# A change to a kernel

A Trainium2 kernel in raw Bass. Each change is traced through the code before it is run; then its result is given, and at the end why.

## The inputs

From the reference program:

~~~python
D_MODEL = 1024
BATCH = 1
SEQ = 1024
DEPTH = 2
DEC_BATCH = 1
DEC_SEQ = 32
PAST_LEN = 1024
CHUNK = 64
N_META = 16
Q_BLOCK = 128
GROUP_W = D_MODEL // 4
D_MIX = 4 * GROUP_W
H_A = 4
DK_A = GROUP_W // H_A
DV_A = GROUP_W // H_A
H_B = 4
HD_B = GROUP_W // H_B
FOX_BIAS_MEAN = 2.0
H_C = 4
HD_C = GROUP_W // H_C
H_IDX = 8
D_IDX = 32
TOP_K_MAX = 256
IDX_SCALE = (H_IDX * D_IDX) ** -0.5
H_D = 4
HD_D = GROUP_W // H_D
ROPE_BASE = 10000.0
EPS = 1e-6
SPLIT_SIZES = (
    GROUP_W, GROUP_W, GROUP_W, GROUP_W,
    GROUP_W, GROUP_W, GROUP_W, H_B, GROUP_W,
    GROUP_W, HD_C, HD_C, GROUP_W, H_IDX * D_IDX, D_IDX, H_IDX,
    GROUP_W, GROUP_W, GROUP_W, GROUP_W,
)
N_IN = sum(SPLIT_SIZES)
kernel_name = 'hymba_hgrn2_fox_dsa_retnet_stream'
_drawn_inputs = setup_inputs
def setup_inputs(seed: int = 0) -> dict:
    key = jax.random.key(seed)
    ks = jax.random.split(key, 17)
    nrm = lambda k, s, scale=1.0: jax.random.normal(k, s, jnp.float32) * scale
    return {
        'x_prompt': nrm(ks[0], (BATCH, SEQ, D_MODEL)),
        'x_sample': nrm(ks[1], (DEC_BATCH, DEC_SEQ, D_MODEL)),
        'state_hgrn': nrm(ks[2], (DEPTH, DEC_BATCH, H_A, DK_A, DV_A), 0.5),
        'cache_fox_k': nrm(ks[3], (DEPTH, DEC_BATCH, PAST_LEN, H_B, HD_B)),
        'cache_fox_v': nrm(ks[4], (DEPTH, DEC_BATCH, PAST_LEN, H_B, HD_B)),
        'cache_fox_logf': jax.nn.log_sigmoid(FOX_BIAS_MEAN + nrm(ks[5], (DEPTH, DEC_BATCH, PAST_LEN, H_B))),
        'cache_dsa_k': nrm(ks[6], (DEPTH, DEC_BATCH, PAST_LEN, HD_C)),
        'cache_dsa_v': nrm(ks[7], (DEPTH, DEC_BATCH, PAST_LEN, HD_C)),
        'cache_dsa_idx_k': nrm(ks[8], (DEPTH, DEC_BATCH, PAST_LEN, D_IDX)),
        'state_ret': nrm(ks[9], (DEPTH, DEC_BATCH, H_D, HD_D, HD_D), 0.5),
        'meta_tokens': nrm(ks[10], (N_META, D_MODEL)),
        'w_in': nrm(ks[11], (DEPTH, D_MODEL, N_IN), D_MODEL ** -0.5),
        'w_out': nrm(ks[12], (DEPTH, D_MIX, D_MODEL), D_MIX ** -0.5),
        'fox_bias': FOX_BIAS_MEAN + nrm(ks[13], (DEPTH, H_B), 0.5),
        'hgrn_lb': nrm(ks[14], (DEPTH, H_A * DK_A), 0.5),
        'norm_pre': 1.0 + nrm(ks[15], (DEPTH, D_MODEL), 0.05),
        'norm_post': 1.0 + nrm(ks[16], (DEPTH, D_MODEL), 0.05),
    }
def setup_inputs(seed=0):
    import zlib
    import numpy as np
    out = dict(_drawn_inputs(seed))
    spreads = {}
    factors = {}
    for name, (base, spread) in spreads.items():
        noise = np.random.default_rng([zlib.crc32(name.encode()), seed]).standard_normal(out[name].shape)
        drawn = base * np.exp(spread * noise) if base else spread * noise
        out[name] = __import__('jax').numpy.asarray(drawn.astype(out[name].dtype))
    for name, factor in factors.items():
        out[name] = (out[name] * factor).astype(out[name].dtype)
    return out
~~~

## The kernel

This version passes the check below. Parts that the changes do not touch are left out, as marked.

~~~python
from contextlib import ExitStack
import numpy as np
import concourse.bass as bass
from concourse import mybir
F32, BF16, U8, I32 = mybir.dt.float32, mybir.dt.bfloat16, mybir.dt.uint8, mybir.dt.int32
ALU = mybir.AluOpType
ACT = mybir.ActivationFunctionType
X = mybir.AxisListType.X
P = 128
D, DEPTH, SEQ, NS, META, PAST = 1024, 2, 1024, 32, 16, 1024
H, HD = 4, 64
NI, DI = 8, 32
# ... lines 13 to 15 left out
NT = 1 + SEQ // P
CH = D // P
HALF = 64
SMETA = HALF - META
NCACHE = PAST // P
N_IN = 4012
AQ, AF, AI, AG, BQ, BK, BV, BF, BG = 0, 256, 512, 768, 1024, 1280, 1536, 1792, 1796
CQ, CK, CV, CG, CIQ, CIK, CIW, DQ, DK, DV, DG = 2052, 2308, 2372, 2436, 2692, 2948, 2980, 2988, 3244, 3500, 3756
GROUPS = [(CIQ, DQ)] + [(c, min(c + 512, CIQ)) for c in range(BQ, CIQ, 512)] + [(c, c + 512) for c in (*range(0, BQ, 512), *range(DQ, N_IN, 512))]
NG = len(GROUPS)
# ... lines 26 to 30 left out
def constants():
# ... lines 32 to 52 left out
    rows = np.zeros((P, NT))
# ... lines 54 to 74 left out
    c0 = np.arange(HALF)
# ... lines 76 to 88 left out
    def pack(parts, dtype):
        at, where, cols = 0, {}, []
# ... lines 91 to 104 left out
def encoder(nc, ins, outs, cf_d, cb_d, cm_d, cf_at, cb_at, cm_at):
    (x_prompt, x_sample, state_hgrn, cache_fox_k, cache_fox_v, cache_fox_logf, cache_dsa_k, cache_dsa_v,
     cache_dsa_idx_k, state_ret, meta_tokens, w_in, w_out, fox_bias, hgrn_lb, norm_pre, norm_post) = ins
# ... lines 108 to 110 left out
    prj_d = nc.dram_tensor("projected", (NT * P, N_IN), F32, kind="Internal").ap()
    res_t = res_d.rearrange("(t p) n -> t p n", p=P)
    prj_t = prj_d.rearrange("(t p) n -> p t n", p=P)
    ctx = ExitStack()
    with ctx:
        def sb(name, shape, dt=F32):
            return ctx.enter_context(nc.sbuf_tensor(name, shape, dt))
        all_sems = []
        def sem(name):
# ... lines 120 to 125 stand in the diff
        def C(name):
            return cf[:, slice(*cf_at[name])]
        def CB(name):
            return cb[:, slice(*cb_at[name])]
        wring = sb("wring", [P, 2 * CH * 512])
        xnT_arena = sb("xnT_arena", [P, CH * NT * P])
# ... lines 132 to 142 left out
        ARENA = 21900
        arena = sb("arena", [P, ARENA])
        xnT = xnT_arena[:, :].rearrange("p (c n) -> p c n", c=CH)
        def carve(base, size):
            at = [0]
# ... lines 148 to 158 left out
        cut = carve(arena, ARENA)
        WMAX = width(NT - 1)
        UNITS = ["s"] + list(range(2, NT))
        uw = {"s": SW, **{t: width(t) for t in range(2, NT)}}
        score = {u: cut([uw[u]]) for u in UNITS}
# ... lines 164 to 174 left out
        idxc = cut([NCACHE, DI])
        ca = carve(xnT_arena, CH * NT * P)
        foxKT = ca([H, WMAX])
        foxV = ca([NT, H * HD])
        ptile = [ca([NT * P]) for _ in range(2)]
        pbuf = relu
        cn = carve(arena[:, sum(uw.values()) + 2 * WMAX:], ARENA - sum(uw.values()) - 2 * WMAX)
        dsaKT = cn([WMAX])
# ... lines 183 to 189 stand in the diff
        lf_all = cn([NT, H])
        lf_t1 = cn([NT, H])
        lf_t2 = cn([NT, H])
        lfc = cn([NCACHE, H])
        negc = cn([NCACHE + 1 + NT, H])
        run_c = cn([NCACHE + 1, H])
        run_p = cn([NT, H])
# ... lines 197 to 238 left out
        ps = ctx.enter_context(nc.psum_tensor("ps", [P, 8 * 512], F32))
# ... lines 240 to 242 left out
        jobs = [(g, t) for g in range(NG) for t in T_all]
        IJ = [(u, h) for u in UNITS for h in range(NI)]
        tile_of = lambda u: 0 if u == "s" else u
        AU = [(m, u) for m in ("fox", "dsa") for u in ["s"] + T_all]
        AJ = [(m, u, h) for m, u in AU for h in ([0] if u == "s" else range(H))]
        KS = {(m, u): ([(m, u, j) for j in range(NCACHE + 1)] if u == "s" else [(m, u, 0)]) for m, u in AU}
        KSL = [k for mu in AU for k in KS[mu]]
        FKS = [k for k in KSL if k[0] == "fox"]
# ... lines 251 to 253 left out
        ld_w = [sem(f"ld_w{i}") for i in range(2)]
        ld_w_slot, ld_w_at = ring(list(range(NG)) + ["out"], len(ld_w))
# ... lines 256 to 260 left out
        p_mm, p_mm_at = sem("p_mm"), steps(jobs)
        p_ev, p_ev_at = sem("p_ev"), steps(jobs)
        st_out = [sem(f"st_out{i}") for i in range(4)]
        st_out_slot, st_out_at = ring([j for j in jobs if j[0] > 0], len(st_out))
        IT = [("c", 0), ("c", 1), ("k", 0), ("k", 1), ("k", 2)] + [("q", u) for u in UNITS]
# ... lines 266 to 270 left out
        i_relu, i_relu_at = sem("i_relu"), steps(IJ)
        i_acc, i_acc_at = sem("i_acc"), steps(IJ)
        pen_done, pen_done_at = sem("pen_done"), steps(UNITS)
        lf_min, lf_ln, lf_ready, lf_sums, lf_negc = (sem(n) for n in ("lf_min", "lf_ln", "lf_ready", "lf_sums", "lf_negc"))
# ... lines 275 to 281 stand in the diff
        lb_diff, lb_exp = sem("lb_diff"), sem("lb_exp")
        ld_q = [sem(f"ld_q{i}") for i in range(2)]
        ld_q_slot, ld_q_at = ring(AU, len(ld_q))
        ka_ready, ka_ready_at = sem("ka_ready"), steps(["ones"] + FKS)
        def pieces_of(mu):
            m, u = mu
            if u == "s":
                return [(PAST, NS, 512 - NS)] + [(j * P, P, 512 + j * P) for j in range(NCACHE)]
            return [(0, HALF, 512 - HALF)] + [(HALF + P * j, P, 512 + P * j) for j in range(u)]
        def span(mu):
            cols = [(c, w) for _, w, c in pieces_of(mu)]
            return min(c for c, _ in cols), max(c + n for c, n in cols)
        def pt_groups(mu):
            ch = pieces_of(mu)
# ... lines 296 to 315 stand in the diff
        a_teA, a_teA_at = sem("a_teA"), steps([a for a in AT if evac_of[a] == "A"])
        a_teD, a_teD_at = sem("a_teD"), steps([a for a in AT if evac_of[a] == "D"])
        a_sc, a_sc_at = sem("a_sc"), steps(AJ)
        a_max, a_max_at = sem("a_max"), steps(AJ)
# ... lines 320 to 328 stand in the diff
        ld_res = [sem(f"ld_res{i}") for i in range(3)]
        ld_res_slot, ld_res_at = ring(T_all, len(ld_res))
        LEV = [(t, j) for t in T_all for j in (["ret", 0] + list(range(1, 6 if t == 0 else 8)))]
        EXPS = [k for k in LEV if k[1] not in ("ret", 0)]
        def pair(k):
            return 2 - 2 * ([j for t, j in LEV if t == k[0]].index(k[1]) % 2)
# ... lines 335 to 378 left out
        with nc.Block() as block:
            @block.sync
            def _(sp):
# ... lines 382 to 385 left out
                sp.dma_start(res_d[0:NS], x_sample[0]).then_inc(ld_init, 16)
# ... lines 387 to 389 left out
                sp.dma_start(res_d[NS:SMETA], arena[0:SMETA - NS, 0:D]).then_inc(ld_init, 16)
# ... lines 391 to 394 left out
            def _(dve):
# ... lines 396 to 402 left out
        with nc.Fori(0, DEPTH) as layer:
            at_layer = bass.ds(layer, 1)
            with nc.Block() as block:
                @block.sync
                def _(sp):
                    def per_layer(src, n):
                        return src[at_layer].broadcast_to([P, n])
                    def w_group(g):
                        a, b = GROUPS[g]
                        dst = wring[:, CH * 512 * (g % 2):CH * 512 * (g % 2) + CH * (b - a)].rearrange("p (c n) -> p c n", c=CH)
                        sp.dma_start(dst, w_in[at_layer, :, a:b].rearrange("o (c p) n -> p (o c) n", p=P)).then_inc(ld_w[ld_w_slot[g]], 16)
# ... lines 414 to 422 left out
                    sp.dma_start(idxc, cache_dsa_idx_k[at_layer, 0].rearrange("o (j p) d -> p (o j) d", p=P)).then_inc(ld_layer, 16)
# ... lines 424 to 427 left out
                    for g in range(2, G_ATT + 2):
                        sp.wait_ge(p_mm, p_mm_at[(g - 2, NT - 1)])
# ... lines 430 to 438 left out
                    sp.dma_start(lfc, cache_fox_logf[at_layer, 0].rearrange("o (j p) h -> p (o j) h", p=P)).then_inc(ld_fox, 16)
                    sp.dma_start(dsaKV, prj_t[:, :, CK:CK + 2 * HD]).then_inc(ld_dsa, 16)
                    sp.dma_start(dsaKc, cache_dsa_k[at_layer, 0].rearrange("o (j p) d -> p (o j) d", p=P)).then_inc(ld_dsa, 16)
                    sp.dma_start(dsaVc, cache_dsa_v[at_layer, 0].rearrange("o (j p) d -> p (o j) d", p=P)).then_inc(ld_dsa, 16)
# ... lines 443 to 472 stand in the diff
                            sp.wait_ge(a_tr, a_tr_at[("q",) + AU[n - 2]])
# ... lines 474 to 482 stand in the diff
                        shape = "o t h d -> (o t) (h d)" if n == 256 else "o t d -> (o t) d"
                        op, os_ = out_p[at_layer, 0].rearrange(shape), out_s[at_layer, 0].rearrange(shape)
                        sp.dma_start(op[0:META], prj_d[SMETA:HALF, col:col + n]).then_inc(st_misc, 16)
                        sp.dma_start(op[META:], prj_d[P:, col:col + n]).then_inc(st_misc, 16)
                        sp.dma_start(os_, prj_d[0:NS, col:col + n]).then_inc(st_misc, 16)
                        misc += 48
                    for s in range(4):
                        keys = [j for j in jobs if j[0] > 0 and st_out_slot[j] == s]
                        sp.wait_ge(st_out[s], st_out_at[keys[-1]])
                    sp.wait_ge(attend_end["A"], 1)
                    sp.wait_ge(attend_end["D"], 1)
                    sp.wait_ge(attend_end["P"], 1)
                    for s, src in ((s_hgrn, state_hgrn), (s_ret, state_ret)):
                        for e in range(2):
                            sp.dma_start(s[e * HD:(e + 1) * HD, 0, :, :],
                                         src[at_layer, 0].rearrange("o (g e) k v -> e k (o g) v", e=2)[e]).then_inc(st_init, 16)
                    def mix_loads(t):
# ... lines 500 to 503 left out
                        sp.dma_start(LA[t % 3], prj_d[r, 0:768].rearrange("p (a n) -> p a n", a=3)).then_inc(ld_mix[ld_mix_slot[t]], 16)
                        sp.dma_start(LD[t % 3], prj_d[r, DQ:DQ + 768].rearrange("p (a n) -> p a n", a=3)).then_inc(ld_mix[ld_mix_slot[t]], 16)
                        for i, col in enumerate((AG, BG, CG, DG)):
                            sp.dma_start(LG[t % 3][:, i, :], prj_d[r, col:col + 256]).then_inc(ld_mix[ld_mix_slot[t]], 16)
# ... lines 508 to 539 left out
                def _(pe):
                    mm, tr = nc.tensor.matmul, nc.tensor.transpose
# ... lines 542 to 551 left out
                    def project(g, t, free):
                        a, b = GROUPS[g]
                        k = jobs.index((g, t))
                        if t == 0:
                            pe.wait_ge(ld_w[ld_w_slot[g]], ld_w_at[g])
# ... lines 557 to 562 left out
                        o.then_inc(p_mm, 1)
# ... lines 564 to 567 left out
                    def index_turn(n):
                        what, i = IT[n]
# ... lines 570 to 574 left out
                                o = tr(bank(b, P * g, P), idxtok[:, tile_of(i), g * P:(g + 1) * P], C("ident"))
# ... lines 576 to 582 left out
                    for n, (u, h) in enumerate(IJ):
# ... lines 584 to 589 left out
                        rows = NS if u == "s" else P
# ... lines 591 to 597 left out
                    def forget_sums():
# ... lines 599 to 606 left out
                        mm(sums(NCACHE, 1, NS), C("sum1")[:, 0:NS], run_c[:, NCACHE], start=False, stop=True)
                        mm(sums(NCACHE + 1, 1), C("tri0"), lf_all[:, 0, :], start=True, stop=True)
                        mm(sums(NCACHE + 2, NT - 1), C("tri1"), flat(lf_all[:, 1:]), start=True, stop=False)
                        o = mm(sums(NCACHE + 2, NT - 1), C("sum1"), flat(run_p[:, 1:]), start=False, stop=True)
                        o.then_inc(lf_sums, 1)
                    for k in range(NT, len(jobs)):
                        project(*jobs[k], jobs[k - 6] if k >= NT + 6 else None)
# ... lines 614 to 637 stand in the diff
                                pe.wait_ge(ld_dsa, 48)
# ... lines 639 to 651 stand in the diff
                        if h == 0:
                            pe.wait_ge(a_teA, a_teA_at[("q",) + mu])
# ... lines 654 to 660 stand in the diff
                        for key, w, col in sorted(pieces_of(mu)):
                            col += base
                            if runs and runs[-1][0] + runs[-1][1] == key and runs[-1][2] + runs[-1][1] == col and col % 512:
                                runs[-1][1] += w
                            else:
                                runs.append([key, w, col])
                        for key, w, col in runs:
# ... lines 668 to 673 left out
                            else:
# ... lines 675 to 679 left out
                                if m == "dsa" and u >= 2:
                                    adds.append((CB("identb"), pen[u][:, key:key + w], 0, w))
                            if u == "s":
                                for hh in range(H):
                                    o = mm(ps[32 * hh:32 * hh + 32, col:col + w], qt[:, hh, 0:NS], kt[:, hh if m == "fox" else 0, key:key + w],
                                           start=True, stop=not adds, skip_group_check=True)
                            else:
                                o = mm(ps[:, col:col + w], qt[:, h, :], kt[:, h if m == "fox" else 0, key:key + w], start=True, stop=not adds, skip_group_check=True)
# ... lines 688 to 714 stand in the diff
                                else:
                                    v = dsaVc[:, i - 1, :] if i else dsaKV[0:NS, 0, HD:2 * HD]
                                    o = mm(ps[:, o0:o0 + HD], pt, v, start=(i == 0), stop=(i == len(ch) - 1), skip_group_check=True)
                            else:
                                v = foxV[0:w, i, h * HD:(h + 1) * HD] if m == "fox" else dsaKV[0:w, i, HD:2 * HD]
                                o = mm(ps[:, o0:o0 + HD], pt, v, start=(i == 0), stop=(i == len(ch) - 1), skip_group_check=True)
                        o.then_inc(a_pv, 1)
                    pe.wait_ge(lf_negc, 1)
                    pe.wait_ge(pad_keys, 1)
# ... lines 724 to 732 stand in the diff
                    pe.wait_ge(attend_end["D"], 1)
                    hp = lambda h: (HD * (h % 2), HD * (h % 2) + HD)
                    pe.wait_ge(ld_w[ld_w_slot["out"]], ld_w_at["out"])
                    def project_out(t, first, stop):
# ... lines 737 to 822 left out
                def copy_p(copy, a, te, own_sem, own):
                    _, m, u, h, g = a
# ... lines 825 to 828 left out
                    at = 4 * g * P
# ... lines 830 to 841 left out
                def _(act):
                    own = [0]
                    A = nc.scalar.activation
# ... lines 845 to 876 left out
                    act.dma_start(dsa_idx_k_p[at_layer, 0, 0:META].rearrange("o t d -> (o t) d"), idxtok[SMETA:HALF, 0, 256:256 + DI]).then_inc(st_misc, 16)
                    act.dma_start(dsa_idx_k_p[at_layer, 0, META:].rearrange("o (j p) d -> p (o j) d", p=P), idxtok[:, 1:, 256:256 + DI]).then_inc(st_misc, 16)
                    act.dma_start(dsa_idx_k_s[at_layer, 0].rearrange("o t d -> (o t) d"), idxtok[0:NS, 0, 256:256 + DI]).then_inc(st_misc, 16)
                    def index_evac(n):
                        what, i = IT[n]
                        act.wait_ge(i_tr, i_tr_at[IT[n]])
                        b = 6 + n % 2
                        if what == "q":
                            if UNITS.index(i) >= 2:
                                act.wait_ge(i_sc, i_sc_at[(UNITS[UNITS.index(i) - 2], NI - 1)])
                            for r in range(4):
                                rows = slice(DI * r, DI * r + DI)
# ... lines 889 to 893 left out
                        elif i == 0:
                            nc.scalar.copy(ikTs[:, PAST:SW], bank(b, 0, NS)).then_inc(act_own, one_more(own))
# ... lines 896 to 905 left out
                    for n, (u, h) in enumerate(IJ):
                        if h == 0 and 6 + n // NI < len(IT):
                            index_evac(6 + n // NI)
                        rows = NS if u == "s" else P
# ... lines 910 to 912 left out
                        A(relu[n % 2][0:rows, 0:uw[u]], ps[0:rows, 1536 * (n % 2):1536 * (n % 2) + uw[u]], ACT.Relu).then_inc(i_relu, 1)
                    for k in range(NT, len(jobs)):
                        evacuate(k)
                        if jobs[k] == (G_ATT + 1, NT - 1):
                            act.wait_ge(lf_min, 1)
                            A(lf_t1, lf_all, ACT.Abs).then_inc(act_own, one_more(own))
                            act.wait_ge(act_own, own[0])
                            A(lf_t1, lf_t1, ACT.Exp, scale=-1.0).then_inc(act_own, one_more(own))
                            act.wait_ge(act_own, own[0])
                            A(lf_t1, lf_t1, ACT.Ln, bias=C("one")).then_inc(lf_ln, 1)
                        if jobs[k] == (NG - 2, NT - 1):
                            act.wait_ge(lf_sums, 1)
                            cs = ps[:, 7 * 512:7 * 512 + H * (NCACHE + 1 + NT)].rearrange("p (i h) -> p i h", h=H)
                            nc.scalar.mul(negc[:, 0:NCACHE], cs[:, 0:NCACHE], -1.0).then_inc(act_own, one_more(own))
                            nc.scalar.mul(negc[0:NS, NCACHE], cs[0:NS, NCACHE], -1.0).then_inc(act_own, one_more(own))
                            nc.scalar.mul(negc[:, NCACHE + 1:], cs[:, NCACHE + 1:], -1.0).then_inc(act_own, one_more(own))
                            act.wait_ge(act_own, own[0])
                            nc.scalar.copy(oss, C("one")).then_inc(lf_negc, 1)
                    act.wait_ge(lf_ready, 1)
                    act.dma_start(fox_logf_p[at_layer, 0, 0:META].rearrange("o t h -> (o t) h"), lf_all[SMETA:HALF, 0, :]).then_inc(st_logf, 16)
                    act.dma_start(fox_logf_p[at_layer, 0, META:].rearrange("o (j p) h -> p (o j) h", p=P), lf_all[:, 1:, :]).then_inc(st_logf, 16)
                    act.dma_start(fox_logf_s[at_layer, 0].rearrange("o t h -> (o t) h"), lf_all[0:NS, 0, :]).then_inc(st_logf, 16)
                    def turn_evac(a):
                        b = tbank[a]
                        act.wait_ge(a_tr, a_tr_at[a])
                        if a[0] == "k":
                            _, m, u, j = a
                            rows = NS if u == "s" and j == NCACHE else P
                            col = (P * j if u == "s" else max(0, width(u - 1))) if u != 0 else 0
                            n_ = HALF if u == 0 else rows
                            if m == "fox":
                                o = nc.scalar.copy(foxKT[0:HD + 1, :, col:col + n_], ps[0:HD + 1, 512 * b:512 * b + 512].rearrange("p (h n) -> p h n", h=H)[:, :, 0:n_])
                            else:
                                o = nc.scalar.copy(dsaKT[0:HD, col:col + n_], ps[0:HD, 512 * b:512 * b + n_])
                        elif a[0] == "q":
                            kd = HD + 1 if a[1] == "fox" else HD
                            o = nc.scalar.mul(QT[unit_no[a[1:]] % 2][0:kd], ps[0:kd, 512 * b:512 * b + 512].rearrange("p (h n) -> p h n", h=H), HD ** -0.5)
                        else:
                            if job_no[a[1:4]] >= 2:
                                act.wait_ge(a_pv, a_pv_at[AJ[job_no[a[1:4]] - 2]])
                            copy_p(nc.scalar.copy, a, a_teA, act_own, own)
                            return
                        o.then_inc(a_teA, 1)
                    def exp(m, u, h):
                        mu, n = (m, u), job_no[(m, u, h)]
                        act.wait_ge(a_max, a_max_at[(m, u, h)])
                        lo, hi = span(mu)
                        s, base = n % 4, 1536 * (n % 2)
                        A(pbuf[n % 2][:, 0:hi - lo], ps[:, base + lo:base + hi], ACT.Exp, bias=mneg[:, s:s + 1], accum_out=rsum[:, s:s + 1]).then_inc(a_exp, 1)
                    act.wait_ge(pad_keys, 1)
# ... lines 963 to 974 stand in the diff
                    act.wait_ge(st_logf, 48)
                    nc.scalar.copy(oss, C("one")).then_inc(attend_end["A"], 1)
                    act.wait_ge(attend_end["A"], 1)
                    act.wait_ge(attend_end["D"], 1)
                    act.wait_ge(attend_end["P"], 1)
                    act.wait_ge(a_pv, a_pv_at[AJ[-1]])
                    def start_forget(t):
                        act.wait_ge(ld_mix[ld_mix_slot[t]], ld_mix_at[t] * 6)
                        A(sig[t % 2], LA[t % 3][:, 1, :], ACT.Exp, scale=-1.0).then_inc(x_sig, 1)
                    def start_gates(t):
# ... lines 985 to 987 left out
                        A(e, LG[t % 3].rearrange("p a b -> p (a b)"), ACT.Exp, scale=-1.0).then_inc(act_own, one_more(own))
                        act.wait_ge(act_own, own[0])
                        A(e, e, ACT.Identity, bias=C("one")).then_inc(x_eg, 1)
                    def log_forget(t):
# ... lines 992 to 994 left out
                        A(lfA[t % 2], sig[t % 2], ACT.Ln).then_inc(x_lf, 1)
                    def norm_out(t):
# ... lines 997 to 999 left out
                        A(sq_out, bank(4, 0, D), ACT.Square, accum_out=oss).then_inc(act_own, one_more(own))
                        act.wait_ge(act_own, own[0])
                        A(orr, oss, ACT.Ln, scale=1.0 / D, bias=C("eps")).then_inc(act_own, one_more(own))
                        act.wait_ge(act_own, own[0])
                        A(orr, orr, ACT.Exp, scale=-0.5).then_inc(x_or, 1)
                    def norm_heads(t):
                        act.wait_ge(x_hs, x_hs_at[t])
                        A(hr, hs, ACT.Ln, scale=1.0 / HD, bias=C("eps")).then_inc(act_own, one_more(own))
                        act.wait_ge(act_own, own[0])
                        A(hr, hr, ACT.Exp, scale=-0.5).then_inc(x_hr, 1)
# ... lines 1010 to 1017 left out
                    for t in T_all:
# ... lines 1019 to 1023 left out
                        A(expb, bank(0, 0, 256), ACT.Exp).then_inc(act_own, one_more(own))
                        A(kex, bank(0, 256, 256), ACT.Exp).then_inc(x_eb, 1)
# ... lines 1026 to 1029 left out
                        for i in range(8):
                            if i < len(exps):
# ... lines 1032 to 1039 left out
                                A(ev[:, :, 0], dv[:, :, 0], ACT.Exp, scale=-1.0).then_inc(act_own, one_more(own))
                                A(ev[:, :, 1], dv[:, :, 1], ACT.Exp).then_inc(x_E, 1)
# ... lines 1042 to 1056 left out
                        nc.scalar.copy(oAD.rearrange("p (k e) d -> p e k d", e=2),
                                                ps[:, 6 * 512:].rearrange("p (e x) -> p e x", e=2)[:, :, 0:256].rearrange("p e (k d) -> p e k d", d=HD)).then_inc(act_own, one_more(own))
# ... lines 1059 to 1065 left out
                def _(dve):
# ... lines 1067 to 1092 left out
                    V.tensor_copy(ikrep[:, 0:NCACHE], idxc[:, :, None, :].broadcast_to([P, NCACHE, 4, DI])).then_inc(dve_own, one_more(own))
                    V.tensor_copy(ikrep[:, NCACHE:], idxtok[:, :, None, 256:256 + DI].broadcast_to([P, NT, 4, DI])).then_inc(i_rep, 1)
                    V.tensor_scalar(iw16[:, :, :], idxtok[:, :, NIX - NI:NIX], (NI * DI) ** -0.5, None, ALU.mult).then_inc(dve_own, one_more(own))
                    dve.wait_ge(dve_own, own[0])
                    for n, (u, h) in enumerate(IJ):
                        rows = NS if u == "s" else P
# ... lines 1099 to 1108 left out
                    for u in UNITS[1:]:
                        V.memset(score[u][:, 0:SMETA], -BIG).then_inc(dve_own, one_more(own))
                        V.memset(score[u][0:HALF, uw[u] - HALF:], -BIG).then_inc(dve_own, one_more(own))
# ... lines 1112 to 1115 left out
                    def count(op, thr, into):
                        for i, u in enumerate(UNITS):
                            r = rows_of(u)
                            th_ = thr if isinstance(thr, float) else thr[r, i:i + 1]
                            V.tensor_scalar(cmp_out[r, (i % 2) * WMAX:(i % 2) * WMAX + uw[u]], score[u][r], th_, 0.0, op, ALU.add, accum_out=into[r, i:i + 1]).then_inc(dve_own, one_more(own))
# ... lines 1121 to 1127 left out
                    V.tensor_tensor(kp8, neg8, C("flipk"), ALU.mult).then_inc(dve_own, one_more(own))
                    dve.wait_ge(dve_own, own[0])
                    V.tensor_scalar(kp8, kp8, float(TOP), None, ALU.add).then_inc(dve_own, one_more(own))
                    for i, u in enumerate(UNITS):
                        V.tensor_scalar(score[u][rows_of(u)], score[u][rows_of(u)], sg8[rows_of(u), i:i + 1], None, ALU.mult).then_inc(dve_own, one_more(own))
# ... lines 1133 to 1145 left out
                    for i, u in enumerate(UNITS):
                        V.tensor_scalar(score[u][rows_of(u)], score[u][rows_of(u)], sg8[rows_of(u), i:i + 1], None, ALU.mult).then_inc(dve_own, one_more(own))
                    dve.wait_ge(dve_own, own[0])
                    for i, u in enumerate(UNITS):
# ... lines 1150 to 1152 left out
                        V.tensor_scalar(keep, score[u][r], thr8[r, i:i + 1], 0.0, ALU.is_gt, ALU.add, accum_out=gcnt8[r, i:i + 1]).then_inc(dve_own, one_more(own))
                        V.tensor_scalar(equal, score[u][r], thr8[r, i:i + 1], None, ALU.is_equal).then_inc(dve_own, one_more(own))
# ... lines 1155 to 1163 left out
                        o.then_inc(pen_done, 1)
                        dve.wait_ge(pen_done, pen_done_at[u])
                    dve.wait_ge(p_mm, p_mm_at[jobs[-1]])
                    V.memset(foxKT[HALF:], 0.0).then_inc(pad_keys, 1)
# ... lines 1168 to 1174 stand in the diff
                            for h in range(H):
                                r = slice(32 * h, 32 * h + 32)
                                if h == H - 1:
                                    dve.wait_ge(dve_own, own[0])
                                src = ps[r, o0 + (HD * h if m == "fox" else 0):o0 + (HD * h if m == "fox" else 0) + HD]
                                o = V.tensor_scalar(o_bc[0:NS, 0, c0 + HD * h:c0 + HD * h + HD], src, rinv[r, n % 4:n % 4 + 1], None, ALU.mult)
                                if h < H - 1:
                                    o.then_inc(dve_own, one_more(own))
                            o.then_inc(a_o, 1)
                        else:
                            r = slice(32, HALF) if u == 0 else slice(0, P)
                            o = V.tensor_scalar(o_bc[r, u, c0 + HD * h:c0 + HD * h + HD], ps[r, o0:o0 + HD], rinv[r, n % 4:n % 4 + 1], None, ALU.mult)
                            o.then_inc(a_o, 1)
                    for what, key in PLAN:
                        if what == "score":
                            m, u, h = key
                            n = job_no[key]
                            dve.wait_ge(a_sc, a_sc_at[key])
# ... lines 1193 to 1205 stand in the diff
                    V.memset(ors, 1.0).then_inc(attend_end["D"], 1)
                    dve.wait_ge(attend_end["A"], 1)
                    dve.wait_ge(attend_end["D"], 1)
# ... lines 1209 to 1232 left out
                    def residual(t):
# ... lines 1234 to 1236 left out
                        if t == 0:
                            V.tensor_tensor(ors, orr, C("live"), ALU.mult).then_inc(dve_own, one_more(own))
# ... lines 1239 to 1254 left out
                    for t in T_all:
# ... lines 1256 to 1274 left out
                        V.tensor_tensor(QbD, QKD[:, 0], C("gq" + v), ALU.mult).then_inc(dve_own, one_more(own))
                        V.memset(attA, 0.0).then_inc(dve_own, one_more(own))
                        dve.wait_ge(dve_own, own[0])
                        def take(k):
                            dve.wait_ge(x_lv, x_lv_at[k])
                            if k != levels[0]:
                                dve.wait_ge(x_cp, x_cp_at[LEV[LEV.index(k) - 1]])
# ... lines 1282 to 1338 left out
                def _(pool):
# ... lines 1340 to 1350 left out
                    nc.gpsimd.memset(QA[0][:, :, HD:HD + 1], HD ** 0.5).then_inc(pool_own, one_more(own))
                    nc.gpsimd.memset(QA[1][:, :, HD:HD + 1], HD ** 0.5).then_inc(ka_ready, 1)
                    pool.wait_ge(ka_ready, ka_ready_at["ones"])
# ... lines 1354 to 1370 left out
                    nc.gpsimd.tensor_scalar(run_p[:, 1], lf_all[:, 0], C("sum0")[:, 0:1], None, ALU.mult).then_inc(pool_own, one_more(own))
                    for t in range(1, NT - 1):
                        pool.wait_ge(pool_own, own[0])
                        nc.gpsimd.tensor_tensor(run_p[:, t + 1], run_p[:, t], lf_all[:, t], ALU.add).then_inc(pool_own, one_more(own))
                    pool.wait_ge(pool_own, own[0])
# ... lines 1376 to 1385 stand in the diff
                    pool.wait_ge(attend_end["D"], 1)
                    pool.wait_ge(attend_end["P"], 1)
                    G = nc.gpsimd
                    half = HD // 2
                    def rotate(t):
                        pool.wait_ge(ld_mix[ld_mix_slot[t]], ld_mix_at[t] * 6)
                        cosv = C("cos")[:, t * half:(t + 1) * half][:, None, :].broadcast_to([P, 4 * H, half])
# ... lines 1393 to 1403 left out
                        G.tensor_tensor(kendD[t % 2].rearrange("p (h d) -> p h d", h=H), rp[:, H:].rearrange("p h a d -> p h (a d)"),
                                        C("gk0" if t == 0 else "gk1")[:, :, None].broadcast_to([P, H, HD]), ALU.mult).then_inc(x_rope, 1)
# ... lines 1406 to 1431 left out
        with nc.Block() as block:
            @block.sync
            def _(sp):
                sp.dma_start(y_prompt[0], res_d[P:]).then_inc(ld_const, 16)
                sp.dma_start(y_sample[0], res_d[0:NS]).then_inc(ld_const, 16)
# ... lines 1437 to 1444 left out
def kernel(**inputs):
# ... lines 1446 to 1449 left out
    for name in _INS:
        arrays[f"in_{name}"] = np.ascontiguousarray(inputs[name])
        args.append(nc.dram_tensor(f"in_{name}", arrays[f"in_{name}"].shape, F32, kind="ExternalInput").ap())
    res = [nc.dram_tensor(f"out_{i}", shape, F32, kind="ExternalOutput").ap() for i, shape in enumerate(_OUTS)]
    consts, where = [], []
    for name, (array, at) in zip(("const_a", "const_b", "const_c"), constants()):
        arrays[name] = array
        consts.append(nc.dram_tensor(name, array.shape, F32, kind="ExternalInput").ap())
# ... lines 1458 to 1461 left out
~~~

## The check

Each version is built for the chip and then run in the instruction-level simulator with its race detector on. The run must end, and the outputs must be finite and agree with the reference within bounds. A version can fail by a data race, a semaphore race, a deadlock, NaN or inf, wrong values, a read of memory that it has not written, or a refusal by the build. The simulator fills memory that was never written with NaN and refuses most reads of bytes that still belong to an earlier tile.

## Change 1, to the kernel above

~~~diff
--- before.py
+++ after.py
@@ -120,6 +120,7 @@
             s = ctx.enter_context(nc.semaphore(name))
             all_sems.append(s)
             return s
+        NKA = 5
         cf = sb("cf", [P, cf_d.shape[1]])
         cb = sb("cb", [P, cb_d.shape[1]], BF16)
         cm = sb("cm", [P, cm_d.shape[1]], U8)
@@ -183,7 +184,7 @@
         dsaKV = cn([NT, 2 * HD])
         dsaKc = cn([NCACHE, HD])
         dsaVc = cn([NCACHE, HD])
-        KA = [cn([H, HD + 1]) for _ in range(2)]
+        KA = [cn([H, HD + 1]) for _ in range(NKA)]
         QA = [cn([H, HD + 1]) for _ in range(2)]
         QT = [cn([H, P]) for _ in range(2)]
         blog = cn([NT, H])
@@ -275,7 +276,7 @@
         lf_run = sem("lf_run")
         ld_fox = sem("ld_fox")
         ld_dsa = sem("ld_dsa")
-        ld_k = [sem(f"ld_k{i}") for i in range(2)]
+        ld_k = [sem(f"ld_k{i}") for i in range(NKA)]
         ld_k_slot, ld_k_at = ring(FKS, len(ld_k))
         ld_v = sem("ld_v")
         st_logf = sem("st_logf")
@@ -296,20 +297,35 @@
             return [ch[i:i + 4] for i in range(0, len(ch), 4)]
         AT = []
         def plan_attend():
-            seq = []
-            for n, (m, u, h) in enumerate(AJ):
-                if h == 0:
-                    seq += [("prep", (m, u))]
-                seq += [("score", (m, u, h))]
+            turns = {mu: [("k",) + k for k in KS[mu]] + [("q",) + mu] for mu in AU}
+            seq = [("prep", a) for a in turns[AU[0]]] + [("score", AJ[0])]
+            waiting = []
+            for n, job in enumerate(AJ):
+                mine = [j for j in AJ if j[:2] == job[:2]]
+                at = AU.index(job[:2])
+                if job == mine[0] and at + 1 < len(AU):
+                    waiting = list(turns[AU[at + 1]])
+                some = -(-len(waiting) // (len(mine) - mine.index(job)))
+                now, waiting = waiting[:some], waiting[some:]
+                if n + 1 < len(AJ) and AJ[n + 1][:2] == job[:2]:
+                    seq.append(("score", AJ[n + 1]))
+                    seq += [("prep", a) for a in now]
+                    seq.append(("turn", job))
+                else:
+                    seq.append(("turn", job))
+                    seq += [("prep", a) for a in now]
+                    if n + 1 < len(AJ):
+                        seq.append(("score", AJ[n + 1]))
                 if n > 0:
-                    seq += [("pv", AJ[n - 1])]
+                    seq.append(("pv", AJ[n - 1]))
             return seq + [("pv", AJ[-1])]
         PLAN = plan_attend()
+        job_no = {j: i for i, j in enumerate(AJ)}
+        unit_no = {u: i for i, u in enumerate(AU)}
         for what, key in PLAN:
             if what == "prep":
-                AT.extend(("k",) + k for k in KS[key])
-                AT.append(("q",) + key)
-            elif what == "pv":
+                AT.append(key)
+            elif what == "turn":
                 AT.extend(("p",) + key + (g,) for g in range(len(pt_groups(key[:2]))))
         evac_of = {a: ("D" if a[0] == "p" and a[-1] % 2 == 0 else "A") for a in AT}
         a_tr, a_tr_at = sem("a_tr"), steps(AT)
@@ -320,9 +336,9 @@
         a_exp, a_exp_at = sem("a_exp"), steps(AJ)
         a_pv, a_pv_at = sem("a_pv"), steps(AJ)
         a_o, a_o_at = sem("a_o"), steps(AJ)
-        tbank = {a: 6 + i % 2 for i, a in enumerate(AT)}
-        job_no = {j: i for i, j in enumerate(AJ)}
-        unit_no = {u: i for i, u in enumerate(AU)}
+        preps = [a for a in AT if a[0] != "p"]
+        tbank = {a: (6 + preps.index(a) % 2 if a[1:3] == AU[0] else 6) if a[0] != "p" else 3 * (job_no[a[1:4]] % 2) + a[4] for a in AT}
+        before = {a: ([b for b in preps[:preps.index(a)] if tbank[b] == tbank[a]] or [None])[-1] for a in preps}
         attend_end = {e: sem(f"attend_end_{e}") for e in "ADP"}
         ld_mix = [sem(f"ld_mix{i}") for i in range(3)]
         ld_mix_slot, ld_mix_at = ring(T_all, len(ld_mix))
@@ -443,30 +459,23 @@
                     for g in range(G_ATT + 2, NG):
                         sp.wait_ge(p_mm, p_mm_at[(g - 2, NT - 1)])
                         w_group(g)
-                    for t in (NG - 2, NG - 1):
-                        sp.wait_ge(p_mm, p_mm_at[(t, NT - 1)])
-                    sp.dma_start(wring[:, :].rearrange("p (c n) -> p c n", c=CH),
-                                 w_out[at_layer].rearrange("o (c p) n -> p (o c) n", p=P)).then_inc(ld_w[ld_w_slot["out"]], 16)
                     sp.wait_ge(ka_ready, ka_ready_at["ones"])
                     nk = 0
                     for n, mu in enumerate(AU):
                         m, u = mu
-                        if mu == ("fox", "s"):
-                            sp.dma_start(foxV[:, 0:NCACHE, :], cache_fox_v[at_layer, 0].rearrange("o (j p) h d -> p (o j) (h d)", p=P)).then_inc(ld_v, 16)
-                            sp.dma_start(foxV[0:NS, NCACHE, :], prj_d[0:NS, BV:BV + 256]).then_inc(ld_v, 16)
                         for k in KS[mu] if m == "fox" else []:
-                            if nk >= 2:
-                                sp.wait_ge(a_tr, a_tr_at[("k",) + FKS[nk - 2]])
+                            if nk >= NKA:
+                                sp.wait_ge(a_tr, a_tr_at[("k",) + FKS[nk - NKA]])
                             j = k[2]
                             if u == "s" and j < NCACHE:
                                 src = cache_fox_k[at_layer, 0, j * P:(j + 1) * P].rearrange("o p h d -> (o p) h d")
-                                dst = KA[nk % 2][:, :, 0:HD]
+                                dst = KA[nk % NKA][:, :, 0:HD]
                             elif u == "s":
                                 src = prj_d[0:NS, BK:BK + 256].rearrange("p (h d) -> p h d", h=H)
-                                dst = KA[nk % 2][0:NS, :, 0:HD]
+                                dst = KA[nk % NKA][0:NS, :, 0:HD]
                             else:
                                 src = prj_d[u * P:(u + 1) * P, BK:BK + 256].rearrange("p (h d) -> p h d", h=H)
-                                dst = KA[nk % 2][:, :, 0:HD]
+                                dst = KA[nk % NKA][:, :, 0:HD]
                             sp.dma_start(dst, src).then_inc(ld_k[ld_k_slot[k]], 16)
                             nk += 1
                         if n >= 2:
@@ -474,9 +483,17 @@
                         t = tile_of(u)
                         col = BQ if m == "fox" else CQ
                         sp.dma_start(QA[n % 2][:, :, 0:HD], prj_d[t * P:(t + 1) * P, col:col + 256].rearrange("p (h d) -> p h d", h=H)).then_inc(ld_q[ld_q_slot[mu]], 16)
+                        if mu == ("fox", "s"):
+                            sp.wait_ge(p_mm, p_mm_at[jobs[-1]])
+                            sp.dma_start(foxV[:, 0:NCACHE, :], cache_fox_v[at_layer, 0].rearrange("o (j p) h d -> p (o j) (h d)", p=P)).then_inc(ld_v, 16)
+                            sp.dma_start(foxV[0:NS, NCACHE, :], prj_d[0:NS, BV:BV + 256]).then_inc(ld_v, 16)
                         if mu == ("fox", 0):
                             sp.wait_ge(a_pv, a_pv_at[("fox", "s", 0)])
                             sp.dma_start(foxV, prj_t[:, :, BV:BV + 256]).then_inc(ld_v, 16)
+                            for t in (NG - 2, NG - 1):
+                                sp.wait_ge(p_mm, p_mm_at[(t, NT - 1)])
+                            sp.dma_start(wring[:, :].rearrange("p (c n) -> p c n", c=CH),
+                                         w_out[at_layer].rearrange("o (c p) n -> p (o c) n", p=P)).then_inc(ld_w[ld_w_slot["out"]], 16)
                     misc = 48
                     for out_p, out_s, col, n in ((fox_k_p, fox_k_s, BK, 256), (fox_v_p, fox_v_s, BV, 256),
                                                  (dsa_k_p, dsa_k_s, CK, HD), (dsa_v_p, dsa_v_s, CV, HD)):
@@ -614,24 +631,18 @@
                         if jobs[k] == (NG - 2, 0):
                             forget_sums()
                     pe.wait_ge(p_ev, p_ev_at[jobs[-1]])
-                    def turn_free(a):
-                        i = AT.index(a)
-                        if i >= 2:
-                            prev = AT[i - 2]
-                            if evac_of[prev] == "A":
-                                pe.wait_ge(a_teA, a_teA_at[prev])
-                            else:
-                                pe.wait_ge(a_teD, a_teD_at[prev])
-                    def prep(mu):
-                        m, u = mu
-                        for k in KS[mu]:
-                            a = ("k",) + k
-                            turn_free(a)
-                            b, rows = tbank[a], (NS if u == "s" and k[2] == NCACHE else P)
+                    def prepare(a):
+                        m, u = a[1:3]
+                        if before[a] is not None:
+                            pe.wait_ge(a_teA, a_teA_at[before[a]])
+                        b = tbank[a]
+                        if a[0] == "k":
+                            k = a[1:]
+                            rows = NS if u == "s" and k[2] == NCACHE else P
                             if m == "fox":
                                 pe.wait_ge(ka_ready, ka_ready_at[k])
                                 pe.wait_ge(ld_k[ld_k_slot[k]], ld_k_at[k])
-                                ka = KA[FKS.index(k) % 2]
+                                ka = KA[FKS.index(k) % NKA]
                                 for h in range(H):
                                     o = tr(ps[0:HD + 1, 512 * b + P * h:512 * b + P * h + rows], ka[0:rows, h, :], C("ident")[0:rows, 0:rows])
                             else:
@@ -639,13 +650,18 @@
                                 src = dsaKc[:, k[2], :] if u == "s" and k[2] < NCACHE else dsaKV[0:rows, tile_of(u), 0:HD]
                                 o = tr(ps[0:HD, 512 * b:512 * b + rows], src, C("ident")[0:rows, 0:rows])
                             o.then_inc(a_tr, 1)
-                        a = ("q",) + mu
-                        turn_free(a)
-                        pe.wait_ge(ld_q[ld_q_slot[mu]], ld_q_at[mu])
-                        kd = HD + 1 if m == "fox" else HD
-                        for h in range(H):
-                            o = tr(ps[0:kd, 512 * tbank[a] + P * h:512 * tbank[a] + P * h + P], QA[unit_no[mu] % 2][:, h, 0:kd], C("ident"))
-                        o.then_inc(a_tr, 1)
+                        else:
+                            mu = (m, u)
+                            pe.wait_ge(ld_q[ld_q_slot[mu]], ld_q_at[mu])
+                            kd = HD + 1 if m == "fox" else HD
+                            for h in range(H):
+                                o = tr(ps[0:kd, 512 * b + P * h:512 * b + P * h + P], QA[unit_no[mu] % 2][:, h, 0:kd], C("ident"))
+                            o.then_inc(a_tr, 1)
+                    def turned(job):
+                        for te, te_at, e in ((a_teA, a_teA_at, "A"), (a_teD, a_teD_at, "D")):
+                            mine = [g for g in range(len(pt_groups(job[:2]))) if evac_of[("p",) + job + (g,)] == e]
+                            if mine:
+                                pe.wait_ge(te, te_at[("p",) + job + (mine[-1],)])
                     def scores(m, u, h):
                         mu, n = (m, u), job_no[(m, u, h)]
                         base = 1536 * (n % 2)
@@ -654,7 +670,7 @@
                             if m == "dsa" and (u == "s" or u >= 2):
                                 pe.wait_ge(pen_done, pen_done_at[u])
                         if n >= 2:
-                            pe.wait_ge(a_o, a_o_at[AJ[n - 2]])
+                            turned(AJ[n - 2])
                         qt = QT[unit_no[mu] % 2]
                         kt = foxKT if m == "fox" else dsaKT[:, None, :]
                         runs = []
@@ -688,27 +704,27 @@
                             for i, (lhs, rhs, at, n_) in enumerate(adds):
                                 o = mm(ps[:, col + at:col + at + n_], lhs, rhs, start=False, stop=(i == len(adds) - 1), skip_group_check=True)
                         o.then_inc(a_sc, 1)
-                    def values(m, u, h):
+                    def turn(m, u, h):
                         mu, n = (m, u), job_no[(m, u, h)]
                         lo, _ = span(mu)
                         pe.wait_ge(a_exp, a_exp_at[(m, u, h)])
                         for g, chunk in enumerate(pt_groups(mu)):
                             a = ("p", m, u, h, g)
-                            turn_free(a)
                             for i, (key, w, col) in enumerate(chunk):
                                 col -= lo
                                 o = tr(ps[0:w, 512 * tbank[a] + P * i:512 * tbank[a] + P * i + P], pbuf[n % 2][:, col:col + w], C("ident"))
                             o.then_inc(a_tr, 1)
-                        for te, te_at, e in ((a_teA, a_teA_at, "A"), (a_teD, a_teD_at, "D")):
-                            mine = [g for g in range(len(pt_groups(mu))) if evac_of[("p", m, u, h, g)] == e]
-                            if mine:
-                                pe.wait_ge(te, te_at[("p", m, u, h, mine[-1])])
+                    def values(m, u, h):
+                        mu, n = (m, u), job_no[(m, u, h)]
+                        turned((m, u, h))
+                        if n >= 1:
+                            pe.wait_ge(a_o, a_o_at[AJ[n - 1]])
                         if m == "fox" and h == 0:
                             pe.wait_ge(ld_v, 32 if u == "s" else 48)
                         ch = pieces_of(mu)
                         for i, (key, w, _) in enumerate(ch):
                             pt = ptile[n % 2][0:w, P * i:P * i + P]
-                            o0 = 1536 * (n % 2)
+                            o0 = 7 * 512
                             if u == "s":
                                 if m == "fox":
                                     o = mm(ps[:, o0:o0 + 256], pt, foxV[0:w, i - 1 if i else NCACHE, :], start=(i == 0), stop=(i == len(ch) - 1), skip_group_check=True)
@@ -724,9 +740,11 @@
                     pe.wait_ge(pad_rest, 1)
                     for what, key in PLAN:
                         if what == "prep":
-                            prep(key)
+                            prepare(key)
                         elif what == "score":
                             scores(*key)
+                        elif what == "turn":
+                            turn(*key)
                         else:
                             values(*key)
                     pe.wait_ge(attend_end["A"], 1)
@@ -963,12 +981,10 @@
                     act.wait_ge(pad_rest, 1)
                     for what, key in PLAN:
                         if what == "prep":
-                            for k in KS[key]:
-                                turn_evac(("k",) + k)
-                            turn_evac(("q",) + key)
+                            turn_evac(key)
                         elif what == "score":
                             exp(*key)
-                        else:
+                        elif what == "turn":
                             for g in range(len(pt_groups(key[:2]))):
                                 if evac_of[("p",) + key + (g,)] == "A":
                                     turn_evac(("p",) + key + (g,))
@@ -1168,7 +1184,7 @@
                     def finish(m, u, h):
                         n = job_no[(m, u, h)]
                         dve.wait_ge(a_pv, a_pv_at[(m, u, h)])
-                        o0, c0 = 1536 * (n % 2), 0 if m == "fox" else 256
+                        o0, c0 = 7 * 512, 0 if m == "fox" else 256
                         V.reciprocal(rinv[:, n % 4:n % 4 + 1], rsum[:, n % 4:n % 4 + 1]).then_inc(dve_own, one_more(own))
                         dve.wait_ge(dve_own, own[0])
                         if u == "s":
@@ -1193,13 +1209,13 @@
                             lo, hi = span((m, u))
                             s, base = n % 4, 1536 * (n % 2)
                             V.tensor_reduce(mneg[:, s:s + 1], ps[:, base + lo:base + hi], X, ALU.max, negate=True).then_inc(a_max, 1)
-                        elif what == "pv":
-                            m, u, h = key
-                            for g in range(len(pt_groups((m, u)))):
+                        elif what == "turn":
+                            for g in range(len(pt_groups(key[:2]))):
                                 a = ("p",) + key + (g,)
                                 if evac_of[a] == "D":
                                     dve.wait_ge(a_tr, a_tr_at[a])
                                     copy_p(V.tensor_copy, a, a_teD, dve_own, own)
+                        elif what == "pv":
                             finish(*key)
                     dve.wait_ge(a_o, a_o_at[AJ[-1]])
                     dve.wait_ge(dve_own, own[0])
@@ -1376,10 +1392,10 @@
                     nc.gpsimd.memset(small[:, 85:86], 0.0).then_inc(lf_run, 1)
                     pool.wait_ge(lf_negc, 1)
                     for n, k in enumerate(FKS):
-                        if n >= 2:
-                            pool.wait_ge(a_tr, a_tr_at[("k",) + FKS[n - 2]])
+                        if n >= NKA:
+                            pool.wait_ge(a_tr, a_tr_at[("k",) + FKS[n - NKA]])
                         rows = NS if k[1] == "s" and k[2] == NCACHE else P
-                        nc.gpsimd.tensor_copy(KA[n % 2][0:rows, :, HD:HD + 1], negc[0:rows, n, :][:, :, None]).then_inc(ka_ready, 1)
+                        nc.gpsimd.tensor_copy(KA[n % NKA][0:rows, :, HD:HD + 1], negc[0:rows, n, :][:, :, None]).then_inc(ka_ready, 1)
                     pool.wait_ge(ka_ready, ka_ready_at[FKS[-1]])
                     nc.gpsimd.memset(small[:, 84:85], 0.0).then_inc(attend_end["P"], 1)
                     pool.wait_ge(attend_end["A"], 1)
~~~

### Trace

1. Hunks in order.
   - `NKA = 5`.
   - `KA` grows from 2 to 5 buffers of [4, 65] fp32 in the `cn` carve.
   - `ld_k` grows from 2 to 5 semaphores.
   - `plan_attend` is rewritten: single-turn "prep" items, a new "turn" item, "pv" one job later; `AT` follows it.
   - `tbank`: preps in banks 6/7 for `AU[0]` and in bank 6 after that; probability transposes in banks `3 * (n % 2) + g`. `before` is new.
   - SP: the `w_out` load moves after the `("fox", 0)` wait; the `foxV` loads move after the first `QA` load; `KA` is indexed mod 5.
   - PE: `turn_free` goes; `prepare`, `turned`, `turn` and a shorter `values` writing bank 7 come in.
   - ACT and DVE loops follow the new items; `finish` reads bank 7.
   - Pool indexes `KA` mod 5.

2. Space. Three more `KA` buffers add 3 * 260 = 780 floats. If `width(t)` is 64 + 128t (its definition is left out, but `pieces_of` implies it), the scores take 1056 + 4928 = 5984 floats and `2 * WMAX` is 2176, so `cn` has 21900 - 8160 = 13740. The visible `cn` pieces come to about 6430. Lines 197 to 238 are left out, so the exact total cannot be formed, but about 7300 floats remain after the visible pieces. Nothing printed points to an overflow.

3. `KA` slots. `ld_k_slot` comes from a ring of 5 over `FKS`, and PE uses `KA[FKS.index(k) % NKA]`, so slot and semaphore agree. SP reuses slot n % 5 after `a_tr` of `FKS[nk - NKA]`, as does Pool for column HD. SP writes columns 0:64 and Pool writes column 64, disjoint bytes. `a_tr` rises only with the PE transpose that read the buffer, after PE waited for `ld_k`. This closes.

4. First units of the plan. `AU[0]` is ("fox","s") with nine k turns and one q; the list opens with ten preps and score `AJ[0]`.
   - n=0: `mine` holds one job and `waiting` is k and q of (fox,0), so `some` = 2. The next job belongs to another unit: turn AJ0, prep k(fox,0), prep q(fox,0), score AJ1. No pv, since `if n > 0` fails.
   - n=1, job (fox,0,0): `waiting` becomes k and q of (fox,1), and `some` = ceil(2/4) = 1. AJ2 is in the same unit: score AJ2, prep k(fox,1), turn AJ1, then pv AJ0.
   - n=2: score AJ3, prep q(fox,1), turn AJ2, pv AJ1.
   - n=4 (h=3): turn AJ4, score AJ5, pv AJ3.
   - (fox,8): the ten turns of (dsa,s) are split 3, 3, 2, 2.

   `AT` is built in this order, and PE, ACT and DVE walk the same `PLAN`, so the counts of `a_tr`, `a_teA` and `a_teD` match their steps.

5. Do probability transposes land on scores still being read? The turn for n waits on `a_exp` of n, which follows `a_max` of n, so both readers of banks 3*(n%2)..+2 are done. Nine pieces make three groups, g = 0..2, which fit the three banks. Score n+2 waits on `turned(AJ[n - 2])` relative to itself, covering both `a_teA` and `a_teD`. Closed.

6. Bank 7. In the first unit, preps 1, 3, 5, 7 and 9 use it; prep 9 is the q turn. `scores` at h == 0 waits for `a_teA` of that q before any values. Later preps use bank 6 only. `values` n waits for `a_o` of n-1, so `finish` has left bank 7. The forget sums in bank 7 were read before `lf_negc`, on which PE waits. The first later prep in bank 6, index 10, waits for prep 8 through `before`. Closed.

7. K columns written during scoring. k(fox,1) writes `foxKT` columns 64:192 while scores of (fox,0) read 0:64. k(fox,0) writes columns 0:64 only after the transpose that PE issues behind the scores of (fox,s). The Trainium skill states that matmuls complete in program order on TensorE, so the `a_tr` increment covers those reads. Closed.

8. `foxV` and `w_out`. `foxV` lies in `xnT_arena`; its first load still sits behind `sp.wait_ge(p_mm, p_mm_at[jobs[-1]])`. The prompt load still waits for `a_pv` of (fox,s,0), which protects the cached values. `w_out` still waits for the last projections, and PE still waits on `ld_w` for "out". The data hazards close. Earlier `KA` loads read `prj_d` columns BK (group 1); SP has by then waited for the matmuls of group 6, and the store waits sit in lines left out, so no race is shown there.

9. Does the prefetch in the plan agree with SP's order? SP, iteration n=0: nine `KA` loads, the fifth-back waits met by PE's first transposes, `QA[0]`, then the two `foxV` loads bringing `ld_v` to 32. Iteration n=1, mu = ("fox", 0): the `KA` load nk=9 waits on `FKS[4]`, which is met; `QA[1]` is loaded; then
   `if mu == ("fox", 0): sp.wait_ge(a_pv, a_pv_at[("fox", "s", 0)])`.
   SP stops here until `a_pv` is 1. The `KA` load for (fox,1), `FKS[10]`, is issued only in iteration n=2.

10. PE up to `a_pv` = 1. From step 4: turn AJ0, k(fox,0), q(fox,0), score AJ1, score AJ2, prep k(fox,1), turn AJ1, pv AJ0. The prep k(fox,1) runs `pe.wait_ge(ld_k[ld_k_slot[k]], ld_k_at[k])` for `FKS[10]`, slot 0, third use, value 48. Slot 0 has received loads nk=0 and nk=5 only, so it stands at 32. PE's wait comes ahead of `values` for AJ0, the only place that increments `a_pv` the first time.

11. Can anything break the ring? PE needs `FKS[10]` loaded; only the SP loop loads `KA`, and it is in order behind its `a_pv` wait. That wait needs pv AJ0, which PE issues after the prep. Five `KA` buffers do not help: slot 0 is free (k5 has been transposed), but the load is not issued. The old plan put pv (fox,s,0) after the prep of (fox,0) and before the prep of (fox,1), so SP was released in time. `T_all` is defined in an unprinted line, but the (fox,0) iteration and the job order place 0 first among the tiles. The cycle does not depend on timing.

12. Anything met sooner? Until that point the job 0 and job 1 accesses closed in steps 5 to 7. `exp` of AJ2 writes `pbuf[0]` after `a_sc` of AJ2, which PE issues after turn AJ0 has read it. `rsum` and `mneg` use n % 4. No race appears earlier.

13. Weighing. One fault is certain on every schedule in the first layer: SP waits for `a_pv` of (fox,s,0), while PE waits for the key load of (fox,1) that SP has queued behind it. Space and the hidden store waits are only weak possibilities. The forecast is a deadlock.

Verdict before the run: it deadlocks (chance of passing: 3 in 100).

### Result

The version deadlocked.

~~~text
DeadlockException: Deadlock detected!
simulate(): machine quiescent with 43 timeline(s) still parked — deadlock:
  core 0 I-1693: parked on SemWait { wait: SyncWait { sync_type: semaphore, id: 136, ant_name: Some("ld_k0"), wait_mode: sem_ge_imm, wait_value: Some(48), wait_reg: None }, receive_overhead_ns: 29 }
  core 0 I-276: parked on SemWait { wait: SyncWait { sync_type: semaphore, id: 154, ant_name: Some("a_pv"), wait_mode: sem_ge_imm, wait_value: Some(1), wait_reg: None }, receive_overhead_ns: 0 }
  core 0 I-5324: parked on SemWait { wait: SyncWait { sync_type: semaphore, id: 148, ant_name: Some("a_tr"), wait_mode: sem_ge_imm, wait_value: Some(16), wait_reg: None }, receive_overhead_ns: 8 }
[cut]
~~~

## Trying a fix

Steps 9 to 11 found this. I-1693 is PE's wait for `ld_k0` 48, the `FKS[10]` load; I-276 is SP's `a_pv` 1 wait; I-5324 is ACT's wait for `a_tr` 16, the (fox,1) key transpose. SP must queue that load first. The list is cut.

~~~diff
--- before.py
+++ after.py
@@ -488,5 +488,5 @@
                             sp.dma_start(foxV[:, 0:NCACHE, :], cache_fox_v[at_layer, 0].rearrange("o (j p) h d -> p (o j) (h d)", p=P)).then_inc(ld_v, 16)
                             sp.dma_start(foxV[0:NS, NCACHE, :], prj_d[0:NS, BV:BV + 256]).then_inc(ld_v, 16)
-                        if mu == ("fox", 0):
+                        if mu == ("fox", 1):
                             sp.wait_ge(a_pv, a_pv_at[("fox", "s", 0)])
                             sp.dma_start(foxV, prj_t[:, :, BV:BV + 256]).then_inc(ld_v, 16)
~~~

SP now issues the (fox,1) key and query loads before its `a_pv` wait, so PE reaches pv of (fox,s,0). The prompt `foxV` load still follows that wait, and `ld_v` reaches 48 for the next pv, whose preceding preps need only loads already queued. The (fox,2) loads come later and are first needed after that pv. Remaining risk lies in the enlarged carve and in aliases within left-out lines. Chance of passing: 86 in 100.

The patched version passed the check.

The run confirms that the moved wait frees the queue and that the enlarged carve holds; the patched version was not run on a chip. The patch cures the fault and keeps `foxV` protected. It gives up issuing the `w_out` and prompt `foxV` loads ahead of the (fox,1) loads. `PLAN` was another place to mend. "I-5324 is ACT's wait" is unproven: Pool's wait before filling `FKS[15]` asks for the same count.

## Why change 1 failed

The code sets the rule: a queue may not wait for an event that needs a load queued behind that wait. In the starting kernel the value product of ("fox", "s", 0) preceded the whole preparation of ("fox", 1), so SP was released before PE needed the next key load. The cycle lies in the program's own waits and in-order queues, so a chip would hang too (not run).

The trace in hindsight. The forecast was right, and by the real cause. Steps 9 to 11 decided it, and they hold. The 32 on slot 0 comes from the code, not from the message. The counts recompute: NG is 9, so the last wait in SP's loop over `w_group(g)` is for group 6; the visible `cn` pieces sum to 6428 floats; the turns split 3, 3, 2, 2.

Step 2 rested on an unprinted `width` and left-out buffers, step 8 on store waits in left-out lines, and step 11 on an unprinted `T_all`. That the patched version passes with these same parts settles the space doubt and the simulated race doubts; it says nothing about a chip.

To carry over. When a plan moves the preparation of a unit ahead of an earlier unit's value product, walk the loading queue beside it and check that no load this preparation needs is queued behind a wait for that product.
